# Two-layer hybrid mLSTM and windowed-attention transformer with adaptive normalization and MLP

A Trainium2 kernel in Tile, and a series of changes to it. Each change is traced through the code, then its result is given.

The kernel runs two layers over five blocks of 128 tokens: projections, an mLSTM, neighbourhood and sliding-window attention, an output projection and an MLP, each half closed by a scaled residual and a layer norm. GEMM inputs are split into a high and a low part and multiplied in three TensorE passes that accumulate in PSUM. Generators in `queue` interleave attention, mLSTM, modulation and transpose work with the GEMMs, driven by the estimated time `T`; `drain` runs them to their end, waiting for group `"ada"` only when `all` is set. Residual rows live in the five `res` tiles of `self.R`, the transposed activations in `Xt`, and the rows passed between layers in the DRAM tile `xd`. Dependencies between written accesses, and slot releases after a tile's last access, order the engines.

## The inputs

The reference program's inputs, by name, type and shape:

~~~text
x_prompt: float32 [1, 128, 1024]
x_sample: float32 [1, 512, 1024]
cache_swa_k: float32 [1, 2, 2, 256, 64]
cache_swa_v: float32 [1, 2, 2, 256, 64]
cache_nat_k: float32 [1, 2, 6, 256, 64]
cache_nat_v: float32 [1, 2, 6, 256, 64]
state_mlstm_C: float32 [1, 2, 2, 4, 64, 64]
state_mlstm_n: float32 [1, 2, 2, 4, 64]
state_mlstm_m: float32 [1, 2, 2, 4]
c: float32 [1, 1024]
c_ctx: float32 [1024]
w_ada: float32 [2, 1024, 6144]
b_ada: float32 [2, 6144]
w_in: float32 [2, 1024, 2832]
b_in: float32 [2, 2832]
mlstm_fbias: float32 [2, 2, 4]
mlstm_norm_g: float32 [2, 256]
swa_sink: float32 [2, 6]
nat_rpb: float32 [2, 6, 15, 31]
w_out: float32 [2, 1024, 1024]
ln1_g: float32 [2, 1024]
ln1_b: float32 [2, 1024]
w_mlp1: float32 [2, 1024, 4096]
w_mlp2: float32 [2, 4096, 1024]
ln2_g: float32 [2, 1024]
ln2_b: float32 [2, 1024]
~~~

## The kernel

This version passes the check below. Parts that the changes do not touch are left out, as marked.

~~~python
import itertools
from contextlib import ExitStack
import numpy as np
import concourse.bass as bass
import concourse.tile as tile
from concourse import mybir
from concourse._compat import with_exitstack
F32 = mybir.dt.float32
I32 = mybir.dt.int32
F32R = mybir.dt.float32r
AF = mybir.ActivationFunctionType
ALU = mybir.AluOpType
AX = mybir.AxisListType
PSUM = bass.MemoryType.PSUM
DRAM = bass.MemoryType.DRAM
L = 2
D = 1024
NT = 5
TOK = 640
ALPHA = (2 * L) ** 0.25
EPS = 1e-5
SC = 0.125
KST = (0, 8, 24, 32)
BTYPE = (0, 1, 1, 2)
ML_FIRST, ML_SECOND = (((0, 1, 2),), ((0, 1, 2),)), (3,)
YB_ML, YB_NAT, YB_SWA = (0, 1), (2, 3, 4), (5, 6, 7)
WINDOW = {"attn": 2, "chain": 1, "feat": 2, "kout": 1, "ada": 1}
YORDER = (0, 1, 2, 3, 4, 5, 6, 7)
class Net:
    def __init__(self, ctx, tc, I, O):
        self.tc, self.nc, self.I, self.O = tc, tc.nc, I, O
        pool = lambda n, b, **k: ctx.enter_context(tc.tile_pool(name=n, bufs=b, **k))
# ... lines 33 to 46 left out
        self.dr = pool("dr", 1, space=DRAM)
        self.queue, self.T = [], 0.0
        self.feat = [0] * NT
        self.late = []
    def add(self, gen, group, delay=0.0):
        self.queue.append([gen, group, self.T + delay])
    def eligible(self):
        seen = {}
        for s in self.queue:
            seen[s[1]] = seen.get(s[1], 0) + 1
            if seen[s[1]] <= WINDOW[s[1]]:
                yield s
    def pump(self):
        go = True
        while go:
            go = False
            for s in self.eligible():
                if s[2] <= self.T:
                    try:
                        cost, delay = next(s[0])
                        self.T += cost
                        s[2] = self.T + delay
                    except StopIteration:
                        self.queue.remove(s)
                    go = True
                    break
    def q(self, cost):
        self.T += cost
        self.pump()
    def drain(self, all=False):
        while any(all or s[1] != "ada" for s in self.queue):
            self.T = max(self.T, min(s[2] for s in self.eligible()))
            self.pump()
    def wait_feat(self, t):
        while min(self.feat[: t + 1]) == 0:
            self.T = max(self.T, min(s[2] for s in self.eligible()))
            self.pump()
    def setup(self):
        nc, I = self.nc, self.I
        one = self.one
        self.ident = one.tile([128, 128], F32, name="ident")
        self.cst = cst = one.tile([128, 640], F32, name="cst")
        self.tri = cst[:, 0:256].rearrange("p (a b) -> p a b", a=2)
        self.swm = cst[:, 256:640]
        self.cm = self.swm.rearrange("p (a b) -> p a b", a=3)[:, 0::2, :]
        self.ones_col, self.ones_row = self.tri[:, 0, 127:128], self.tri[0:1, 0, :]
        self.Xt = one.tile([128, 8, 2, TOK], F32R, name="Xt")
        self.X = [self.Xt[:, k] for k in range(8)]
        self.xd = self.dr.tile([TOK, D], F32, name="xd")
        cs = one.tile([128, 8, 32], F32, name="cs")
        nc.vector.memset(cs, 0.0)
        cc = self.sm.tile([128, 8, 2], F32, name="cc", bufs=1)
        nc.sync.dma_start(cc, I["cond"])
        ce = self.sm.tile([128, 8, 2], F32, name="ce", bufs=1)
        nc.vector.tensor_scalar(ce, cc, -87.0, None, ALU.max)
        nc.scalar.activation(ce, ce, AF.Exp, scale=-1.0)
        nc.vector.tensor_scalar(ce, ce, 1.0, None, ALU.add)
        nc.vector.reciprocal(ce, ce)
        nc.vector.tensor_tensor(out=cs[:, :, 0:2], in0=cc, in1=ce, op=ALU.mult)
        self.cs = cs
        self.ada_c, self.ada_done = {}, set()
        self.ada_r = [self.dr.tile([2, 6 * D], F32, name=f"adar{l}") for l in range(L)]
    def ada_load(self, pool, tag, l, i, q, n, k):
        w = pool.tile([128, 4, n], F32, tag=tag, name="adaw")
        src = self.I["w_ada0"][q, k] if l + i == 0 else self.I["w_ada"][3 * l + i - 1, q, k]
        self.nc.sync.dma_start(w, src.rearrange("p (j n) -> p j n", j=4))
        return w
    def ada_mm(self, ps, w, k):
        for j in range(4):
            self.nc.tensor.matmul(ps[32 * j : 32 * j + 32, :], lhsT=self.cs[:, k, :], rhs=w[:, j, :], start=(k == 0), stop=(k == 7))
    def ada_bias(self, l, i, q, n):
        bt = self.sm.tile([128, n], F32, tag="val", name="adab", bufs=2)
        src = self.I["b_ada"][l, i * 2048 : (i + 1) * 2048].rearrange("(j q n) -> q j n", j=4, n=n)
        self.nc.sync.dma_start(bt, src[q].unsqueeze(1).broadcast_to([4, 32, n]))
        return bt
    def ada_fin(self, l, i, q, n, ps, bt):
# ... lines 123 to 128 left out
        pt = self.tp.tile([128, 4, 128], F32, tag="t", name="adapt")
# ... lines 130 to 132 left out
        if (l, i) not in self.ada_c:
            self.ada_c[l, i] = self.one.tile([128, 2, 2, 8], F32, name=f"adac{l}_{i}")
# ... lines 135 to 137 left out
    def ada(self, l, i, n, gap):
        Q = 512 // n
        ps = self.gp.tile([128, Q, n], F32, tag="g", name="adaps")
        todo = [(q, k) for q in range(Q) for k in range(8)]
        ahead = [self.ada_load(self.adp, "aw", l, i, q, n, k) for q, k in todo[:1]]
        for m, (q, k) in enumerate(todo):
            self.ada_mm(ps[:, q, :], ahead.pop(0), k)
            if m + 1 < len(todo):
                ahead.append(self.ada_load(self.adp, "aw", l, i, todo[m + 1][0], n, todo[m + 1][1]))
            yield 0.92 * n / 512, gap
        for q in range(Q):
            bt = self.ada_bias(l, i, q, n)
            self.ada_fin(l, i, q, n, ps[:, q, :], bt)
            yield 0.22, 1.75
        self.ada_done.add((l, i))
    def start(self):
        nc, I, n = self.nc, self.I, 128
        ps = self.op.tile([128, 4, n], F32, tag="o", name="adaps")
        v, w = {}, {}
        def load(q):
            w[q] = [self.ada_load(self.yp, "y", 0, 0, q, n, k) for k in range(8)]
            v[q] = self.qk.tile([128, 2, TOK], F32, tag="qk", name="xTv")
            nc.sync.dma_start(v[q], I["xT"][:, q::4, :])
# ... lines 161 to 164 left out
        A = self.sm.tile([128, 2, 8], F32, name="affA")
# ... lines 166 to 190 left out
    def ada_wait(self, l, i):
        while (l, i) not in self.ada_done:
            self.T = max(self.T, min(s[2] for s in self.eligible()))
            self.pump()
    def affine(self, l, which):
# ... lines 196 to 203 left out
        A = self.sm.tile([128, 2, 8], F32, name="affA")
# ... lines 205 to 207 left out
        B = self.sm.tile([128, 2, 8], F32, name="affB")
# ... lines 209 to 213 left out
    def piece(self, src, n):
        nc = self.nc
        raw = self.wraw.tile([128, n], F32, tag="raw", name="wrawt")
        nc.sync.dma_start(raw, src)
        ws = self.wsp.tile([128, 2, n], F32R, tag="ws", name="wst")
        nc.scalar.copy(ws[:, 0, :], raw)
        nc.vector.tensor_tensor(out=ws[:, 1, :], in0=raw, in1=ws[:, 0, :].bitcast(F32), op=ALU.subtract)
        return ws
    def gemm_tok(self, A, src, n, evac):
        nc = self.nc
        ws = [self.piece(src[:, k, :], n) for k in range(8)]
        for t in range(NT):
            g = self.gp.tile([128, 512], F32, tag="g", name="gtok")
            if A is self.X:
                self.wait_feat(t)
            o = g[:, 0:n]
            cnt = 0
            for k in range(8):
                for hl, wl in ((0, 0), (1, 0), (0, 1)):
                    nc.tensor.matmul(
                        o, lhsT=A[k][:, hl, t * 128 : (t + 1) * 128], rhs=ws[k][:, wl, :],
                        start=(cnt == 0), stop=(cnt == 23),
                    )
                    cnt += 1
                if k % 2 == 1 and k < 7:
                    self.q(6 * n / 2400)
            evac(t, o)
            self.q(6 * n / 2400)
    def feat_pieces(self, src):
        return [self.piece(src[:, j * 512 : (j + 1) * 512], 512) for j in range(2)]
    def gemm_feat(self, *srcs, kgroups=(range(8),)):
        nc = self.nc
        w = [self.feat_pieces(src) for src in srcs]
        g = {}
        for ks in kgroups:
            if len(kgroups) > 1:
                yield
            for h in range(2):
                self.wait_feat(2 if h == 0 else 4)
                for i in range(len(srcs)):
                    if (i, h) not in g and i == 2 and len(kgroups) > 1:
                        s = self.sp.tile([128, 2, 512], F32, tag="s", name="gfeat")
                        g[i, 0], g[i, 1] = s[:, 0, 0:320], s[:, 1, 0:320]
                    if (i, h) not in g:
                        g[i, h] = self.gp.tile([128, 512], F32, tag="g", name="gfeat")[:, 0:320]
                    for n, k in enumerate(ks):
                        for hl, wl in ((0, 0), (1, 0), (0, 1)):
                            nc.tensor.matmul(
                                g[i, h], lhsT=w[i][k // 4][:, wl, (k % 4) * 128 : (k % 4 + 1) * 128],
                                rhs=self.Xt[:, k, hl, h * 320 : (h + 1) * 320],
                                start=(ks is kgroups[0] and n + hl + wl == 0), stop=(ks is kgroups[-1] and n == len(ks) - 1 and wl == 1),
                            )
                        if n % 2 == 1 and (ks is not kgroups[-1] or (h, n) != (1, len(ks) - 1)):
                            self.q(6 * 320 / 2400)
                    if ks is kgroups[-1] and h == 1:
                        self.T += 6 * 320 / 2400
                        yield [g[i, 0], g[i, 1]]
                        if i + 1 < len(srcs):
                            self.q(0)
    def rsqrt(self, v, n):
        nc = self.nc
        w = self.sm.tile([128, 3, 4], F32, tag="rsq", name="rsq")
        y, t, s = w[:, 0, 0:n], w[:, 1, 0:n], w[:, 2, 0:n]
        def vyy():
            if n == 1:
                nc.vector.scalar_tensor_tensor(out=t, in0=y, scalar=v, in1=y, op0=ALU.mult, op1=ALU.mult)
            else:
                nc.vector.tensor_tensor(out=t, in0=y, in1=y, op=ALU.mult)
                nc.vector.tensor_tensor(out=t, in0=t, in1=v, op=ALU.mult)
# ... lines 283 to 290 left out
    def to_feat(self, xh, t, A, B, lg, lb, dst):
        nc = self.nc
        s = 1 if t == 0 else 0
        sl = slice(t * 128, (t + 1) * 128)
        for q in range(2):
            pt = self.tp.tile([128, 4, 128], F32, tag="t", name="pth")
            v = self.sm.tile([128, 4, 128], F32, tag="val", name="val", bufs=2)
            for j in range(4):
                k = 4 * q + j
                nc.tensor.transpose(pt[:, j, :], xh[:, k * 128 : (k + 1) * 128], self.ident)
            for j in range(4):
                k = 4 * q + j
                nc.scalar.activation(v[:, j, :], pt[:, j, :], AF.Identity, scale=A[:, s, k : k + 1], bias=B[:, s, k : k + 1])
            nc.scalar.copy(self.Xt[:, 4 * q : 4 * q + 4, 0, sl], v)
            nc.vector.tensor_tensor(out=self.Xt[:, 4 * q : 4 * q + 4, 1, sl], in0=v, in1=self.Xt[:, 4 * q : 4 * q + 4, 0, sl].bitcast(F32), op=ALU.subtract)
            self.feat[t] = q
            yield 0.45, 1.0
        self.late.append((xh, lg, lb, dst))
    def layer_consts(self, l):
        nc, I = self.nc, self.I
        if not hasattr(self, "lnc"):
            self.lnc = {}
        lnc = self.one.tile([128, 4, 8], F32, name=f"lnc{l}")
        nc.sync.dma_start(lnc, I["lnc"][l])
        self.lnc[l] = lnc
        self.bcol = self.sm.tile([128, 14], F32, name="bcol")
        nc.sync.dma_start(self.bcol, I["bcol"][l])
        snk = self.sm.tile([128, 2, 6], F32, name="snk")
        nc.sync.dma_start(snk[:, 0, :], I["sink"][l : l + 1, :].broadcast_to([128, 6]))
        nc.vector.tensor_scalar(snk[:, 1, :], snk[:, 0, :], -1.0, None, ALU.mult)
        self.snk = snk
    def proj_tok_a(self, l):
        nc, I = self.nc, self.I
        brow = self.ptp.tile([128, 1040], F32, tag="pt", name="brow")
        nc.sync.dma_start(brow, I["brow"][l : l + 1, :].broadcast_to([128, 1040]))
        fb = self.sm.tile([128, 2, 4], F32, name="fb")
        nc.sync.dma_start(fb, I["fbias"][l : l + 1].broadcast_to([128, 2, 4]))
        bg = brow[:, 0:16].rearrange("p (a g h) -> p a g h", a=2, g=2)
        nc.vector.tensor_tensor(out=bg[:, :, 1, :], in0=bg[:, :, 1, :], in1=fb, op=ALU.add)
        self.brow = brow
        scr = self.yp.tile([128, 1280], F32, tag="y", name="mscr")
        self.s_cm = (scr[0:64, 0:256], scr[0:64, 256:512])
        self.s_mrow = scr[0:64, 512:640]
        LG = scr[:, 640:768].rearrange("p (a b) -> p a b", a=2)
        self.s_GB = scr[:, 768:896].rearrange("p (a b) -> p a b", a=2)
        self.s_bc = scr[:, 896:1088].rearrange("p (a b) -> p a b", a=3)
        self.s_W = scr[:, 1088:1280].rearrange("p (a b) -> p a b", a=3)
        self.s_wv = [scr[:, 260 * i : 260 * i + 260].rearrange("p (h d) -> p h d", h=4) for i in range(2)]
        self.vaug = self.yp.tile([128, 5, 4, 65], F32, tag="y", name="vaug")
        nc.vector.memset(LG, 0.0)
        nc.vector.memset(self.vaug[:, :, :, 64:65], 1.0)
        def ev(t, o):
            og = o[:, 0:16].rearrange("p (a g h) -> p a g h", a=2, g=2)
            for dr in range(2):
                pos = t if (dr == 0 or t == 0) else 5 - t
                nc.vector.tensor_tensor(
                    out=LG[:, :, dr * 32 + pos * 4 : dr * 32 + pos * 4 + 4], in0=og[:, dr], in1=bg[:, dr], op=ALU.add)
            nc.vector.tensor_tensor(
                out=self.vaug[:, t, :, 0:64], in0=o[:, 16:272].rearrange("p (h d) -> p h d", h=4),
                in1=brow[:, 16:272].rearrange("p (h d) -> p h d", h=4), op=ALU.add)
        self.gemm_tok(self.X, I["w_ta"][l], 272, ev)
        self.LG = LG
    def proj_tok_b(self, l):
        nc, I = self.nc, self.I
        gmo = self.qk.tile([128, 5, 256], F32, tag="qk", name="gmo")
        sv = self.sm.tile([128, 5, 128], F32, name="sv", bufs=1)
        ng = self.tmp.tile([128, 256], F32, tag="tmp", name="ng")
# ... lines 358 to 360 left out
        def ev(t, o):
            nc.vector.tensor_tensor(out=gmo[:, t, :], in0=o[:, 0:256], in1=brow[:, 272:528], op=ALU.add)
            nc.vector.tensor_tensor(out=sv[:, t, :], in0=o[:, 256:384], in1=brow[:, 528:656], op=ALU.add)
            nc.scalar.activation(gmo[:, t, :], gmo[:, t, :], AF.Tanh, scale=0.5)
            nc.gpsimd.tensor_tensor(out=gmo[:, t, :], in0=gmo[:, t, :], in1=ng, op=ALU.mult)
            nc.gpsimd.tensor_tensor(out=gmo[:, t, :], in0=gmo[:, t, :], in1=ng, op=ALU.add)
            self.gmo_done = t + 1
            if t == 0:
                nc.sync.dma_start(self.O["new_swa_v"][0, l].rearrange("h t d -> t h d"), sv[:, 0, :].rearrange("p (h d) -> p h d", h=2))
        self.gmo, self.sv = gmo, sv
        self.gemm_tok(self.X, I["w_tb"][l], 384, ev)
    def proj_tok_c(self, l):
        nc, I = self.nc, self.I
        nv0 = self.sm.tile([128, 384], F32, name="nv0", bufs=1)
        nvd = self.dr.tile([512, 384], F32, name=f"nvd{l}")
        brow = self.brow
        stage = {}
        def ev(t, o):
            if t == 0:
                dst = nv0
            else:
                if t % 2 == 1:
                    stage[0] = self.tmp.tile([128, 2, 384], F32, tag="tmp", name="nvst")
                dst = stage[0][:, (t - 1) % 2, :]
            nc.vector.tensor_tensor(out=dst, in0=o, in1=brow[:, 656:1040], op=ALU.add)
            if t == 0:
                nc.sync.dma_start(self.O["new_nat_v"][0, l].rearrange("h t d -> t h d"), nv0.rearrange("p (h d) -> p h d", h=6))
            else:
                nc.sync.dma_start(nvd[(t - 1) * 128 : t * 128, :], dst)
        self.gemm_tok(self.X, I["w_tc"][l], 384, ev)
        self.nv0, self.nvd = nv0, nvd
    def proj_ml(self, l, ms, pre=None):
        nc, I = self.nc, self.I
        if ms[0] == 0:
            self.mq = self.yp.tile([128, 2, TOK], F32, tag="y", name="mq")
            self.mk = self.yp.tile([128, 2, TOK], F32, tag="y", name="mk")
        for m, g in zip(ms, pre or self.gemm_feat(*[I["w_f"][l, m] for m in ms])):
            dst = (self.mq if m < 2 else self.mk)[:, m % 2, :].rearrange("p (a b) -> p a b", a=2)
            for h in range(2):
                nc.scalar.activation(dst[:, h], g[h], AF.Identity, bias=self.bcol[:, m : m + 1])
            self.q(0)
            self.ln_late()
        if ms[-1] == 3:
            self.drain()
            self.ktok = self.yp.tile([128, 5, 256], F32, tag="y", name="ktok")
            self.add(self.ktok_prep(), "chain", 1.0)
    def ktok_prep(self):
        nc = self.nc
        for i0 in range(0, 10, 4):
            n = min(4, 10 - i0)
            pt = self.tp.tile([128, 4, 128], F32, tag="t", name="ptk")
# ... lines 412 to 418 left out
    def gates(self, l):
        nc, I, sm = self.nc, self.I, self.sm
        LG = self.LG
        lf = LG[:, 1, :]
        yield 0.0, 1.0
        t0 = sm.tile([128, 64], F32, tag="num", name="gt0", bufs=1)
# ... lines 425 to 430 left out
        ps = self.op.tile([128, 512], F32, tag="o", name="gps")
# ... lines 432 to 435 left out
        GB = self.s_GB
        nc.vector.tensor_copy(GB[:, 1, :], ps[:, 0:64])
        nc.vector.tensor_tensor(out=GB[:, 0, :], in0=LG[:, 0, :], in1=ps[:, 0:64], op=ALU.subtract)
        R = sm.tile([1, 6, 64], F32, tag="val", name="grow", bufs=2)
# ... lines 440 to 442 left out
        pr = self.op.tile([128, 512], F32, tag="o", name="gpr")
# ... lines 444 to 454 left out
        gm = sm.tile([64, 2], F32, name="gm", bufs=1)
# ... lines 456 to 458 left out
        pm = self.op.tile([128, 512], F32, tag="o", name="gpm")
# ... lines 460 to 476 left out
        pb = self.op.tile([128, 512], F32, tag="o", name="gpb")
# ... lines 478 to 484 left out
        md = self.dr.tile([64, 128], F32, name=f"md{l}")
        nc.sync.dma_start(md, mrow)
        yield 0.5, 1.0
        pt = self.op.tile([128, 512], F32, tag="o", name="gpt")
        nc.tensor.transpose(pt[:, 0:64], mrow, self.ident[0:64, 0:64])
        W = self.s_W
# ... lines 491 to 497 left out
    def mlstm(self, l):
        nc, I, O, sm = self.nc, self.I, self.O, self.sm
        GB, bc, W = self.GB, self.bc, self.W
        S = self.qk.tile([128, 2, 4, 2, 65], F32, tag="qk", name="mlst")
# ... lines 502 to 507 left out
        def weighted_v(t, dr):
            wv = self.s_wv[dr]
            c = col(t, dr)
            nc.gpsimd.tensor_tensor(out=wv, in0=self.vaug[:, t], in1=W[:, 0, c : c + 4].unsqueeze(2).to_broadcast([128, 4, 65]), op=ALU.mult)
            return wv
        def block(t):
            hs = sm.tile([128, 4, 64], F32, tag="val", name="hs", bufs=2)
            Dt = self.pp.tile([128, 2, 4, 128], F32, tag="p", name="Dt")
            for dr in range(2):
                r0 = col(t, dr)
                for b in range(2):
                    nc.sync.dma_start(Dt[:, dr, 2 * b : 2 * b + 2], self.md[r0 + b : r0 + 4 : 2, :].unsqueeze(0).broadcast_to([128, 2, 128]))
                nc.gpsimd.tensor_tensor(out=Dt[:, dr], in0=Dt[:, dr], in1=self.cm[:, dr, :].unsqueeze(1).to_broadcast([128, 4, 128]), op=ALU.add)
                for h in range(4):
                    j = 2 * (h % 2) + h // 2
                    nc.scalar.activation(Dt[:, dr, j, :], Dt[:, dr, j, :], AF.Exp, bias=GB[:, 0, r0 + h : r0 + h + 1], scale=-1.0)
            sl = slice(t * 128, (t + 1) * 128)
            sp = self.sp.tile([128, 2, 512], F32, tag="s", name="mls")
# ... lines 526 to 529 left out
            for dr in range(2):
                d = Dt[:, dr].rearrange("p (b a) t -> p b (a t)", b=2)
                nc.vector.scalar_tensor_tensor(out=d, in0=sp[:, :, 0:256], scalar=SC, in1=d, op0=ALU.mult, op1=ALU.mult)
            yield 0.9, 5.0
            ip = self.sp.tile([128, 2, 512], F32, tag="s", name="mli")
            iq = self.op.tile([128, 512], F32, tag="o", name="mli")
            own = (ip[:, :, 0:130].rearrange("p a (b d) -> p a b d", b=2), iq[:, 0:260].rearrange("p (a b d) -> p a b d", a=2, b=2))
            old = ip[:, :, 130:390].rearrange("p a (b i d) -> p i a b d", b=2, i=2)
            num = sm.tile([128, 2, 2, 2, 65], F32, tag="num", name="num", bufs=1)
            for dr in range(2):
                for h in range(4):
                    b, a = divmod(h, 2)
                    nc.tensor.matmul(own[dr][:, a, b, :], lhsT=Dt[:, dr, 2 * a + b, :], rhs=self.vaug[:, t, h, :], start=True, stop=True)
                if dr == 0 and t > 0:
                    for h in range(4):
                        b, a = divmod(h, 2)
# ... lines 546 to 548 left out
            dn = sm.tile([128, 2, 2, 2, 1], F32, tag="dn", name="dn")
            for dr in range(2):
                c = col(t, dr)
                Wh = lambda i: W[:, i, c : c + 4].rearrange("p (b a) -> p a b", a=2).unsqueeze(3)
                if t > 0:
                    nc.vector.tensor_tensor(out=num[:, dr], in0=old[:, dr], in1=Wh(1).to_broadcast([128, 2, 2, 65]), op=ALU.mult)
                    nc.vector.tensor_tensor(out=num[:, dr], in0=num[:, dr], in1=own[dr], op=ALU.add)
                else:
                    nc.vector.tensor_copy(num[:, dr], own[dr])
                nd = num[:, dr].rearrange("p a b d -> p (a b) d")[:, :, 64:65]
# ... lines 559 to 561 left out
            n8 = num.rearrange("p i a b d -> p (i a b) d")[:, :, 0:64]
            nc.vector.tensor_tensor(out=n8, in0=n8, in1=dn.rearrange("p i a b d -> p (i a b) d").to_broadcast([128, 8, 64]), op=ALU.mult)
            nc.vector.tensor_tensor(out=hs.rearrange("p (b a) d -> p a b d", a=2), in0=num[:, 0, :, :, 0:64], in1=num[:, 1, :, :, 0:64], op=ALU.add)
            yield 2.2, 1.75
            d = hs
            st = sm.tile([128, 2, 4], F32, tag="hst", name="hst")
            sq = sm.tile([128, 4, 65], F32, tag="num", name="hsq", bufs=1)[:, :, 0:64]
# ... lines 569 to 575 left out
            nc.vector.tensor_tensor(out=d, in0=d, in1=st[:, 1, :].unsqueeze(2).to_broadcast([128, 4, 64]), op=ALU.mult)
            while self.gmo_done <= t:
                yield 0.0, 1.0
            d2 = d.rearrange("p h d -> p (h d)")
            nc.gpsimd.tensor_tensor(out=d2, in0=d2, in1=self.gmo[:, t, :], op=ALU.mult)
            yield 0.0, 14.0
            pt = self.tp.tile([128, 4, 128], F32, tag="t", name="pty")
# ... lines 583 to 587 left out
        def chain():
            for p in range(1, 4):
                for dr, t in ((0, p), (1, 5 - p)):
                    wv = weighted_v(t, dr)
                    c = col(t, dr)
                    up = self.op.tile([128, 512], F32, tag="o", name="upd")
# ... lines 594 to 601 left out
            cp = self.op.tile([128, 512], F32, tag="o", name="ctxC")
# ... lines 603 to 607 left out
            ce = self.sm.tile([128, 512], F32, name="ctxCe", tag="val", bufs=2)
# ... lines 609 to 616 left out
    def split_qk(self, src, dst):
        nc = self.nc
        nc.scalar.copy(dst[:, 0, :], src)
        nc.vector.tensor_tensor(out=dst[:, 1, :], in0=src, in1=dst[:, 0, :].bitcast(F32), op=ALU.subtract)
    def proj_qk(self, l, m, mode):
# ... lines 622 to 624 left out
        dst = self.qk.tile([128, 2, TOK], F32R, tag="qk", name="qkt")
        if mode == "nk":
# ... lines 627 to 630 left out
            kx = self.sm.tile([128, 128], F32, tag="kx", name="kx", bufs=1)
# ... lines 632 to 635 left out
        v = self.yp.tile([128, 2, TOK], F32, tag="y", name="qkv")
# ... lines 637 to 641 left out
        else:
            for h in range(2):
                nc.scalar.activation(v[:, 0, h * 320 : (h + 1) * 320], g[h], AF.Identity, bias=b)
            if mode == "sk":
                kx = self.sm.tile([128, 128], F32, tag="kx", name="kxs", bufs=1)
# ... lines 647 to 656 left out
    def k_out(self, kx, out):
        nc = self.nc
        pt = self.tp.tile([128, 4, 128], F32, tag="t", name="ptko")
        nc.tensor.transpose(pt[:, 0, :], kx, self.ident)
        ko = self.sm.tile([128, 128], F32, tag="kx", name="ko", bufs=1)
# ... lines 662 to 664 left out
    def load_cache(self, ksrc, vsrc, tag):
        nc = self.nc
        kc = self.sm.tile([128, 2, 256], F32R, tag=tag + "kc", name="kc", bufs=1)
        raw = self.wraw.tile([128, 256], F32, tag="raw", name="kcr")
        nc.sync.dma_start(raw, ksrc)
        self.split_qk(raw, kc)
        vc = self.sm.tile([128, 2, 128], F32, tag=tag + "vc", name="vc", bufs=1)
        nc.sync.dma_start(vc, vsrc)
        return kc, vc
    def score(self, qt, q0, *parts):
        nc = self.nc
        for out, kf in parts:
            for i, (a, b) in enumerate(((0, 0), (1, 0), (0, 1))):
                for h in range(2):
                    r = slice(64 * h, 64 * h + 64)
                    nc.tensor.matmul(out[h], lhsT=qt[r, a, q0 : q0 + 128], rhs=kf(r, b), start=(i == 0), stop=(i == 2))
    def softmax(self, P, nk, sink=None):
        nc, sm = self.nc, self.sm
        nm = sm.tile([128, 8], F32, tag="nm", name="nm", bufs=4)
        nc.vector.tensor_reduce(out=nm[:, 0:2], in_=P[:, :, 0:nk], axis=AX.X, op=ALU.max, negate=True)
        if sink is not None:
            nc.vector.tensor_tensor(out=nm[:, 0:2], in0=nm[:, 0:2], in1=self.snk[:, 1, sink : sink + 2], op=ALU.min)
            nc.vector.tensor_tensor(out=nm[:, 6:8], in0=nm[:, 0:2], in1=self.snk[:, 0, sink : sink + 2], op=ALU.add)
            nc.scalar.activation(nm[:, 6:8], nm[:, 6:8], AF.Exp)
        for h in range(2):
            nc.scalar.activation(P[:, h, 0:nk], P[:, h, 0:nk], AF.Exp, bias=nm[:, h : h + 1], accum_out=nm[:, 2 + h : 3 + h])
        if sink is not None:
            nc.vector.tensor_tensor(out=nm[:, 2:4], in0=nm[:, 2:4], in1=nm[:, 6:8], op=ALU.add)
        nc.vector.reciprocal(nm[:, 4:6], nm[:, 2:4])
        for h in range(2):
            nc.vector.tensor_scalar(P[:, h, 0:nk], P[:, h, 0:nk], nm[:, 4 + h : 5 + h], None, ALU.mult)
        yield 0.0, 3.0
    def pv(self, P, nk, vf, o):
        nc = self.nc
        n = nk // 128
        PT = self.ptp.tile([128, 2, 5, 128], F32, tag="pt", name="PT")
        if n <= 2:
            groups = [[(h, i) for h in range(2) for i in range(n)]]
        else:
            groups = [[(h, i) for i in range(4)] for h in range(2)]
            if n == 5:
                groups.append([(0, 4), (1, 4)])
        for gi, grp in enumerate(groups):
            pt = self.tp.tile([128, 4, 128], F32, tag="t", name="ptp")
            for j, (h, i) in enumerate(grp):
                nc.tensor.transpose(pt[:, j, :], P[:, h, i * 128 : (i + 1) * 128], self.ident)
            if n <= 2:
                dst = PT[:, 0:2, 0:n, :].rearrange("p h i q -> p h (i q)")
                src = pt[:, 0 : 2 * n, :].rearrange("p (h i) q -> p h (i q)", h=2)
            elif gi < 2:
                dst, src = PT[:, gi, 0:4, :], pt
            else:
                dst, src = PT[:, :, 4, :], pt[:, 0:2, :]
            if gi % 2 == 0:
                nc.vector.tensor_copy(dst, src)
            else:
                nc.scalar.copy(dst, src)
            yield 0.11 * len(grp), 0.5
        for i in range(n):
            for h in range(2):
                nc.tensor.matmul(o[64 * h : 64 * h + 64, :], lhsT=vf(h, i), rhs=PT[:, h, i, :], start=(i == 0), stop=(i == n - 1))
        self.T += 0.32 * n
    def put_y(self, yb, cols, src):
        nc = self.nc
        if yb not in self.Y:
            self.Y[yb] = self.yp.tile([128, 2, TOK], F32R, tag="y", name="yT")
        hi, lo = cols(self.Y[yb][:, 0, :]), cols(self.Y[yb][:, 1, :])
        nc.scalar.copy(hi, src)
        nc.vector.tensor_tensor(out=lo, in0=src, in1=hi.bitcast(F32), op=ALU.subtract)
    def nat(self, l, u, qt, kt):
# ... lines 735 to 737 left out
        vt = self.tmp.tile([128, 4, 2, 128], F32, tag="tmp", name="vt")
# ... lines 739 to 743 left out
        def ctx_block():
            s = self.sp.tile([128, 2, 512], F32, tag="s", name="s")
            P = self.pp.tile([128, 2, 640], F32, tag="p", name="P")
            self.score(qt, 0, ([s[:, h, 0:128] for h in range(2)], lambda r, b: kt[r, b, 0:128]))
            nc.scalar.activation(P[:, :, 0:128], s[:, :, 0:128], AF.Copy, scale=SC)
            yield 0.7, 0.0
            yield from self.softmax(P, 128)
            o = self.op.tile([128, 512], F32, tag="o", name="o")
            yield from self.pv(P, 128, lambda h, i: self.nv0[:, (2 * u + h) * 64 : (2 * u + h) * 64 + 64], o[:, 0:128])
            self.put_y(yb, lambda y: y[:, 0:128], o[:, 0:128])
        def block(cb):
            ty = BTYPE[cb]
            if ty not in bt:
                bt[ty] = self.sm.tile([128, 2, 256], F32, tag="num", name="nbias", bufs=1)
                nc.sync.dma_start(bt[ty], I["nbias"][l, u, ty])
            s = self.sp.tile([128, 2, 512], F32, tag="s", name="s")
            P = self.pp.tile([128, 2, 640], F32, tag="p", name="P")
            q0 = 128 + 128 * cb
            nb = lambda r, b: kt[r, b, 128:].rearrange("p (r c) -> p r c", c=64)[:, :, KST[cb] : KST[cb] + 32]
            self.score(qt, q0, ([s[:, h, 0:256] for h in range(2)], nb), ([s[:, h, 256:512] for h in range(2)], lambda r, b: kc[r, b, :]))
            nc.vector.scalar_tensor_tensor(out=P[:, :, 0:256], in0=s[:, :, 0:256], scalar=SC, in1=bt[ty], op0=ALU.mult, op1=ALU.add)
            nc.scalar.activation(P[:, :, 256:512], s[:, :, 256:512], AF.Copy, scale=SC)
            yield 1.3, 0.0
            yield from self.softmax(P, 512)
            o = self.op.tile([128, 512], F32, tag="o", name="o")
            vf = lambda h, i: vt[:, cb, i, h * 64 : h * 64 + 64] if i < 2 else vc[:, i - 2, h * 64 : h * 64 + 64]
            yield from self.pv(P, 512, vf, o[:, 0:128])
            cols = lambda y: y[:, 128:].rearrange("p (r cb c) -> p r cb c", cb=4, c=16)[:, :, cb, :]
# ... lines 772 to 775 left out
    def swa(self, l, g, qt, kt, kc, vc):
        nc = self.nc
        yb = YB_SWA[g]
        def ctx_block():
            s = self.sp.tile([128, 2, 512], F32, tag="s", name="s")
            P = self.pp.tile([128, 2, 640], F32, tag="p", name="P")
            self.score(qt, 0, ([s[:, h, 0:128] for h in range(2)], lambda r, b: kt[r, b, 0:128]))
            nc.scalar.activation(P[:, :, 0:128], s[:, :, 0:128], AF.Copy, scale=SC)
            yield 0.7, 0.0
            yield from self.softmax(P, 128, sink=2 * g)
            o = self.op.tile([128, 512], F32, tag="o", name="o")
            yield from self.pv(P, 128, lambda h, i: self.sv[:, 0, h * 64 : h * 64 + 64], o[:, 0:128])
            self.put_y(yb, lambda y: y[:, 0:128], o[:, 0:128])
        def block(n):
            b0, b1 = max(n - 1, 0), min(n + 1, 3)
            nb = b1 - b0 + 1
            nw = nb * 128
            m0 = (b0 - n + 1) * 128
            s = self.sp.tile([128, 2, 512], F32, tag="s", name="s")
            P = self.pp.tile([128, 2, 640], F32, tag="p", name="P")
# ... lines 796 to 798 left out
            if nb == 3:
                s2 = (self.tp.tile([128, 4, 128], F32, tag="t", name="s2").rearrange("p a b -> p (a b)"),
                      self.op.tile([128, 512], F32, tag="o", name="s3"))
                self.score(qt, q0, ([s[:, h, 0:nw] for h in range(2)], band), ([s2[h][:, 0:256] for h in range(2)], cc))
                for h in range(2):
                    nc.scalar.activation(P[:, h, nw : nw + 256], s2[h][:, 0:256], AF.Copy, scale=SC)
            else:
                self.score(qt, q0, ([s[:, h, 0:nw] for h in range(2)], band), ([s[:, h, 256:512] for h in range(2)], cc))
                nc.scalar.activation(P[:, :, nw : nw + 256], s[:, :, 256:512], AF.Copy, scale=SC)
            nc.vector.scalar_tensor_tensor(
                out=P[:, :, 0:nw], in0=s[:, :, 0:nw], scalar=SC, in1=self.swm[:, m0 : m0 + nw].unsqueeze(1).to_broadcast([128, 2, nw]),
                op0=ALU.mult, op1=ALU.subtract)
            yield 1.5, 0.0
            yield from self.softmax(P, nw + 256, sink=2 * g)
            o = self.op.tile([128, 512], F32, tag="o", name="o")
            vf = lambda h, i: self.sv[:, 1 + b0 + i, h * 64 : h * 64 + 64] if i < nb else vc[:, i - nb, h * 64 : h * 64 + 64]
            yield from self.pv(P, nw + 256, vf, o[:, 0:128])
            self.put_y(yb, lambda y: y[:, q0 : q0 + 128], o[:, 0:128])
# ... lines 817 to 819 left out
    def rowbc(self, pool, tag, src):
        r = pool.tile([128, D], F32, tag=tag, name="row")
        self.nc.sync.dma_start(r, src.broadcast_to([128, D]))
        return r
    def ln_add(self, r, q, o, gr, alpha, st=None):
        nc = self.nc
        qs = slice(q * 512, (q + 1) * 512)
        nc.vector.tensor_tensor(out=o, in0=o, in1=gr[:, qs], op=ALU.mult)
        if alpha == 1.0:
            nc.vector.tensor_tensor(out=r[:, qs], in0=r[:, qs], in1=o, op=ALU.add)
        else:
            nc.vector.scalar_tensor_tensor(out=r[:, qs], in0=r[:, qs], scalar=alpha, in1=o, op0=ALU.mult, op1=ALU.add)
        if st is not None:
            nc.vector.bn_stats(st[:, q, :], r[:, qs])
    def ln_stats(self, st):
        nc = self.nc
        mv = self.sm.tile([128, 2], F32, tag="bmv", name="bmv")
# ... lines 837 to 840 left out
    def tail1(self, l, xsrc):
# ... lines 842 to 848 left out
        A, B = self.affine(l, "m")
        self.R, st = [], []
        for t in range(NT):
            self.R.append(self.qk.tile([128, D], F32, tag="qk", name="res"))
            nc.sync.dma_start(self.R[t], xsrc(t))
            st.append(self.sm.tile([128, 2, 6], F32, tag="bst", name="bst", bufs=NT))
        def ev(q):
            def f(t, o):
                r = self.R[t]
                self.ln_add(r, q, o, gc if t == 0 else gl, ALPHA, st[t])
                if q == 1:
                    mv = self.ln_stats(st[t])
                    nc.vector.tensor_scalar(r, r, mv[:, 0:1], mv[:, 1:2], ALU.subtract, ALU.mult)
                    self.feat[t] = 0
                    self.add(self.to_feat(r, t, A, B, lg, lb, None), "feat", 9.85)
            return f
        for q in range(2):
            self.gemm_tok([self.Y[k] for k in YORDER], I["w_o"][l, q], 512, ev(q))
    def ln_out(self, r, lg, lb, dst):
        nc = self.nc
        nc.vector.tensor_tensor(out=r, in0=r, in1=lg, op=ALU.mult)
        nc.vector.tensor_tensor(out=r, in0=r, in1=lb, op=ALU.add)
        if dst is not None:
            nc.sync.dma_start(dst, r)
    def ln_late(self):
        if self.late:
            self.ln_out(*self.late.pop(0))
    def mlp(self, l):
        nc, I, O = self.nc, self.I, self.O
        NC = 4
        last = l == L - 1
        R = self.R
        st = {}
        for c in range(NC):
            ft = []
            n0 = 4 if c == 0 else 2
            first = [I["w1"][l, c * 8 + j] for j in range(n0)]
            rest = (g for j in range(n0, 8) for g in self.gemm_feat(I["w1"][l, c * 8 + j]))
            for j, g in enumerate(itertools.chain(self.gemm_feat(*first), rest)):
                f = self.tmp.tile([128, 2, 320], F32, tag="tmp", name="f1")
# ... lines 889 to 891 left out
                ft.append(self.yp.tile([128, 2, TOK], F32R, tag="y", name="f1T"))
                y = ft[j].rearrange("p a (h t) -> p a h t", h=2)
                nc.scalar.copy(y[:, 0], f)
                nc.gpsimd.tensor_tensor(out=y[:, 1], in0=f, in1=y[:, 0].bitcast(F32), op=ALU.subtract)
                if c == 0 and j > 2:
                    self.ln_late()
            if c == 0:
                self.drain()
                while self.late:
                    self.ln_late()
                if not last:
                    for i in range(3):
                        self.add(self.ada(l + 1, i, 512, 12.0), "ada")
                gl = self.rowbc(self.pp, "p", self.ada_r[l][0:1, 5 * D : 6 * D])
                gc = self.rowbc(self.pp, "p", self.ada_r[l][1:2, 5 * D : 6 * D])
                lg = self.rowbc(self.ptp, "pt", I["ln"][l, 2:3, :])
                lb = self.rowbc(self.ptp, "pt", I["ln"][l, 3:4, :])
            if c == NC - 1:
                for t in range(NT):
                    st[t] = self.sm.tile([128, 2, 6], F32, tag="bst", name="bst", bufs=NT)
                if not last:
                    self.drain(all=True)
                    self.layer_consts(l + 1)
                    A, B = self.affine(l + 1, "a")
            def ev(q):
                def f(t, o):
                    r = R[t]
                    self.ln_add(r, q, o, gc if t == 0 else gl, ALPHA if c == 0 else 1.0, st.get(t))
                    if c < NC - 1 or q == 0:
                        return
                    mv = self.ln_stats(st[t])
                    if not last:
                        dst = self.xd[t * 128 : (t + 1) * 128, :]
                    elif t == 0:
                        dst = O["y_prompt"][0]
                    else:
                        dst = O["y_sample"][0, (t - 1) * 128 : t * 128, :]
                    if last and t == NT - 1:
                        for h in range(2):
                            hs = slice(h * 512, (h + 1) * 512)
                            nc.vector.scalar_tensor_tensor(out=r[:, hs], in0=r[:, hs], scalar=mv[:, 0:1], in1=lg[:, hs], op0=ALU.subtract, op1=ALU.mult)
                            nc.vector.scalar_tensor_tensor(out=r[:, hs], in0=r[:, hs], scalar=mv[:, 1:2], in1=lb[:, hs], op0=ALU.mult, op1=ALU.add)
                            nc.sync.dma_start(dst[:, hs], r[:, hs])
                        return
                    nc.vector.tensor_scalar(r, r, mv[:, 0:1], mv[:, 1:2], ALU.subtract, ALU.mult)
                    if not last:
                        self.feat[t] = 0
                        self.add(self.to_feat(r, t, A, B, lg, lb, dst), "feat", 9.85)
                    else:
                        self.ln_out(r, lg, lb, dst)
                return f
            for q in range(2):
                self.gemm_tok(ft, I["w2"][l, c, q], 512, ev(q))
    def layer(self, l):
        nc, I = self.nc, self.I
        if l == 0:
            pre = self.start()
            self.add(self.ada(0, 1, 512, 14.0), "ada")
            self.add(self.ada(0, 2, 512, 14.0), "ada")
            xsrc = lambda t: I["xp"] if t == 0 else I["xs"][(t - 1) * 128 : t * 128, :]
        else:
            pre = None
            xsrc = lambda t: self.xd[t * 128 : (t + 1) * 128, :]
        self.gmo_done = 0
        self.Y = {}
        for ms in ML_FIRST[l]:
            self.proj_ml(l, ms, pre)
            pre = None
        while self.late:
            self.ln_late()
        self.proj_tok_a(l)
        self.add(self.gates(l), "chain", 0.5)
        self.proj_ml(l, ML_SECOND)
        self.mlstm(l)
        self.proj_tok_b(l)
        self.proj_tok_c(l)
        self.rope = self.tmp.tile([128, 2, 512], F32, tag="tmp", name="rope")
        nc.sync.dma_start(self.rope, I["rope"])
        skc, svc = self.load_cache(I["skc"][l], I["svc"][l], "s")
        for u in range(3):
            kt = self.proj_qk(l, 4 + 2 * u, "nk")
            qt = self.proj_qk(l, 5 + 2 * u, "nq")
            self.nat(l, u, qt, kt)
            if u == 0:
                skt = self.proj_qk(l, 10, "sk")
            qt = self.proj_qk(l, 11 + u, "sq")
            self.swa(l, u, qt, skt, skc, svc)
        self.drain()
        self.tail1(l, xsrc)
        self.mlp(l)
        self.drain()
@with_exitstack
def hybrid_kernel(ctx: ExitStack, tc: tile.TileContext, I, O):
    net = Net(ctx, tc, I, O)
    net.setup()
    for l in range(L):
        net.layer(l)
def _constants():
    p = np.arange(128)
    ident = np.eye(128, dtype=np.float32)
    s, t = p[:, None], p[None, :]
    tri = np.stack([s <= t, s >= t], 1).astype(np.float32)
    cm = np.where(tri > 0, 0.0, 1e30)
    cst = np.concatenate([tri.reshape(128, 256), cm[:, 0], np.zeros((128, 128)), cm[:, 1]], 1).astype(np.float32)
    tok = np.arange(512)
    freqs = (np.float32(10000.0) ** (-np.arange(16, dtype=np.float32) / np.float32(16))).astype(np.float32)
    d = p % 64
    pos = np.where((d // 32 == 0)[:, None], (tok // 64)[None, :], (tok % 64)[None, :]).astype(np.float32)
    ang = (pos * freqs[d % 16][:, None]).astype(np.float32)
    sign = np.where(d % 32 < 16, -1.0, 1.0).astype(np.float32)[:, None]
    rope = np.stack([np.cos(ang), np.sin(ang) * sign], 1).astype(np.float32)
    return ident, np.ascontiguousarray(cst), np.ascontiguousarray(rope)
def _pack(inp):
    f = {k: np.asarray(v) for k, v in inp.items()}
# ... lines 1006 to 1068 left out
_OUTS = [
# ... lines 1070 to 1074 left out
def kernel(**inputs):
# ... lines 1076 to 1079 left out
    I = {k: nc.dram_tensor(f"in_{k}", v.shape, F32, kind="ExternalInput").ap() for k, v in arrays.items()}
    O = {k: nc.dram_tensor(f"out_{k}", s, F32, kind="ExternalOutput").ap() for k, s in _OUTS}
# ... lines 1082 to 1086 left out
~~~

## The check

Each version is built for the chip and then run in the instruction-level simulator with its race detector on. The run must end, and the outputs must be finite and agree with the reference within bounds. A version can fail by a data race (a PSUM bank conflict among them), a semaphore race, a deadlock, NaN or inf, wrong values, a read of memory that it has not written, or a refusal by the build. The simulator fills memory that was never written with NaN and refuses most reads of bytes that still belong to an earlier tile. Tile gives a tile its slot at its first write; tiles of one tag take their slots in the order in which the code first writes them, while other ready work may be reordered; a deadlock over slots is found when the kernel is built.

## Change 1, to the kernel above

~~~diff
--- before.py
+++ after.py
@@ -305,7 +305,7 @@
             nc.vector.tensor_tensor(out=self.Xt[:, 4 * q : 4 * q + 4, 1, sl], in0=v, in1=self.Xt[:, 4 * q : 4 * q + 4, 0, sl].bitcast(F32), op=ALU.subtract)
             self.feat[t] = q
             yield 0.45, 1.0
-        self.late.append((xh, lg, lb, dst))
+        self.ln_out(xh, lg, lb, dst)
     def layer_consts(self, l):
         nc, I = self.nc, self.I
         if not hasattr(self, "lnc"):
@@ -399,7 +399,6 @@
             for h in range(2):
                 nc.scalar.activation(dst[:, h], g[h], AF.Identity, bias=self.bcol[:, m : m + 1])
             self.q(0)
-            self.ln_late()
         if ms[-1] == 3:
             self.drain()
             self.ktok = self.yp.tile([128, 5, 256], F32, tag="y", name="ktok")
@@ -893,12 +892,8 @@
                 y = ft[j].rearrange("p a (h t) -> p a h t", h=2)
                 nc.scalar.copy(y[:, 0], f)
                 nc.gpsimd.tensor_tensor(out=y[:, 1], in0=f, in1=y[:, 0].bitcast(F32), op=ALU.subtract)
-                if c == 0 and j > 2:
-                    self.ln_late()
             if c == 0:
                 self.drain()
-                while self.late:
-                    self.ln_late()
                 if not last:
                     for i in range(3):
                         self.add(self.ada(l + 1, i, 512, 12.0), "ada")
@@ -957,8 +952,6 @@
         for ms in ML_FIRST[l]:
             self.proj_ml(l, ms, pre)
             pre = None
-        while self.late:
-            self.ln_late()
         self.proj_tok_a(l)
         self.add(self.gates(l), "chain", 0.5)
         self.proj_ml(l, ML_SECOND)
~~~

This change calls `ln_out` at the end of `to_feat` instead of queueing its arguments in `late`, and removes every call of `ln_late`. Two things are to be checked: whether every `ln_out` is written before `ln_add` or `xsrc` reads its rows in `R` or `xd`, and whether `lg` and `lb` keep their slots until the last `ln_out` has read them.

`tail1` adds five `to_feat` generators with `dst` None, and the last pass of `mlp` in layer 0 adds five whose `dst` is a block of `xd`. Each leaves the queue through `StopIteration`, after `self.ln_out(xh, lg, lb, dst)`. The `self.drain()` under `if c == 0:` stands before the first `gemm_tok` of `mlp`, whose `ev` calls `ln_add`; the one after `self.mlp(l)` stands before layer 1's `tail1`. `drain` loops while anything outside group `"ada"` is queued, so all five `ln_out` are written before either reader. Their in-place writes follow the eight transposes of `xh`, and tracked accesses to `r` and `xd` keep that order.

A slot is released after every written access of its tile. `mlp`'s `lg` and `lb` are `pt` tiles; the next `pt` tile is `brow`, written after layer 0's closing `drain`. `tail1`'s rows are last read before `mlp` calls `rowbc`. Each `ln_out` needs only `r`, two loaded rows and earlier transposes, so the rows stay until read, and nothing written later is needed to free them.

Verdict: it passes the check.

Result: the version passed the check.

## Change 2, to the kernel above

~~~diff
--- before.py
+++ after.py
@@ -399,7 +399,6 @@
             for h in range(2):
                 nc.scalar.activation(dst[:, h], g[h], AF.Identity, bias=self.bcol[:, m : m + 1])
             self.q(0)
-            self.ln_late()
         if ms[-1] == 3:
             self.drain()
             self.ktok = self.yp.tile([128, 5, 256], F32, tag="y", name="ktok")
~~~

This change removes the `ln_late` call from `proj_ml`, leaving the loop in `layer` and the calls in `mlp` to empty `late`. Two things are to be checked: whether all five `to_feat` generators of the previous layer have appended to `late` when the loop in `layer` runs, and whether the `lg`, `lb` and `res` slots held until then block no work that must come first.

The last pass of `mlp` in layer 0 adds five `to_feat` generators, and `self.drain()` after `self.mlp(l)` loops until none is queued. Each ends in `self.late.append((xh, lg, lb, dst))`, so layer 1 starts with five entries. `ML_FIRST[1]` is the single group `(0, 1, 2)`; after it, `while self.late:` pops all five, writing ten VectorE operations and five stores to `xd` before `proj_tok_a`. `tail1` loads `xsrc(t)` much later. The entries that `tail1` leaves are popped in `mlp` under `c == 0`.

Until that loop, two `pt` slots and five `qk` slots stay held. Only `proj_ml` writes work in between: tiles of tags `raw`, `ws`, `g`, and `mq` and `mk` of tag `y`. The queue it pumps is empty, since `self.drain(all=True)` had ended the `"ada"` group. The first `pt` tile afterwards is `brow`, and the `qk` tiles of `mlstm` and `proj_tok_b` come later still. Every `ln_out` needs only `r` and rows loaded in layer 0, so each holder is freed by work written before its waiter.

Verdict: it passes the check.

Result: the version passed the check.

## Change 3, to the kernel above

~~~diff
--- before.py
+++ after.py
@@ -893,12 +893,8 @@
                 y = ft[j].rearrange("p a (h t) -> p a h t", h=2)
                 nc.scalar.copy(y[:, 0], f)
                 nc.gpsimd.tensor_tensor(out=y[:, 1], in0=f, in1=y[:, 0].bitcast(F32), op=ALU.subtract)
-                if c == 0 and j > 2:
-                    self.ln_late()
             if c == 0:
                 self.drain()
-                while self.late:
-                    self.ln_late()
                 if not last:
                     for i in range(3):
                         self.add(self.ada(l + 1, i, 512, 12.0), "ada")
~~~

This change removes both places in `mlp` that call `ln_late` for the entries `tail1` leaves in `late`. Two things are to be checked: whether each `R[t]` has been multiplied by `lg` and shifted by `lb` before the first `ln_add` of `mlp` reads it, and whether no entry of `late` still needs `tail1`'s `lg` and `lb` when `mlp` loads its own rows.

After `tail1`, `R[t]` holds the result of `nc.vector.tensor_scalar(r, r, mv[:, 0:1], mv[:, 1:2], ALU.subtract, ALU.mult)`, and five `to_feat` generators append entries naming `lg` and `lb` with `dst` None. The `drain` under `if c == 0:` ends the generators but pops nothing. The next reader is `ln_add`, which takes `R[t]` times `ALPHA`, 4 to the power 0.25. No `ln_out` is written before it, so the residual of all five blocks enters without its gain row and shift row.

When `mlp` calls `rowbc`, those five entries still name `tail1`'s rows. Layer 0's last pass appends five more, so layer 1 finds ten: `proj_ml` pops three, the loop seven. The old five apply `tail1`'s rows to the same `R[t]` after its second normalization, and `mlp`'s rows follow before the store, so `xd` carries both pairs. None of these operations closes a slot circle. In layer 1 `tail1`'s five entries are never popped. The residual entering `y_prompt` and `y_sample` therefore lacks that gain and shift, and the values are wrong.

Verdict: it gives wrong values.

Result: the version gave wrong values.

~~~text
output 0 (1, 128, 1024): relative error 7.536e-02 (under 2e-2 is asked for); farthest at (0, 113, 553): 2.0337796211242676 for 0.19760861992835999
output 1 (1, 512, 1024): relative error 8.098e-02 (under 2e-2 is asked for); farthest at (0, 272, 428): 1.1319820880889893 for -0.41844093799591064
output 2 (1, 2, 2, 128, 64): relative error 1.826e-02 (under 2e-2 is asked for); farthest at (0, 1, 0, 104, 61): 0.42435401678085327 for 0.2972762882709503
output 3 (1, 2, 2, 128, 64): relative error 1.941e-02 (under 2e-2 is asked for); farthest at (0, 1, 0, 41, 40): -1.1169956922531128 for -1.0011084079742432
output 4 (1, 2, 6, 128, 64): relative error 1.822e-02 (under 2e-2 is asked for); farthest at (0, 1, 5, 42, 10): 0.5191352367401123 for 0.6374289989471436
[cut]
~~~
